# A change to a kernel

A Trainium2 kernel in Tile. Each change is traced through the code before it is run; then its result is given, and at the end why.

## The inputs

From the reference program:

~~~python
D_MODEL = 1024
BATCH = 1
SEQ = 512
DEPTH = 2
N_MIXERS = 2
N_ATTN_LAYERS = (DEPTH + 1) // 2
N_SSM_LAYERS = DEPTH // 2
HEAD_DIM = 64
ATTN_HEADS = D_MODEL // HEAD_DIM
ATTN_GROUPS = ((128, 1), (512, 4), (2048, 16))
N_ATTN_GROUPS = len(ATTN_GROUPS)
ATTN_WIDTH = ATTN_HEADS * HEAD_DIM
QKV_WIDTH = N_ATTN_GROUPS * 3 * ATTN_WIDTH
ALIBI_MAX_BIAS = 8.0
NEG_INF = -1e30
SSM_WIDTH = D_MODEL
SSM_GROUP_CH = 16
SSM_GROUPS = SSM_WIDTH // SSM_GROUP_CH
SSM_STATE = 64
SSM_DIRS = 2
SSM_DT_MIN = 1e-3
SSM_DT_MAX = 1e-1
FFN_HIDDEN = -(-8 * D_MODEL // (3 * 256)) * 256
NORM_EPS = 1e-6
kernel_name = "hybrid_dilated_attn_s5_encoder"
_drawn_inputs = setup_inputs
def setup_inputs(seed: int = 0) -> dict:
    key = jax.random.key(seed)
    ks = jax.random.split(key, 22)
    f32 = jnp.float32
    na, ns = N_ATTN_LAYERS, N_SSM_LAYERS
    g, p, c = SSM_GROUPS, SSM_STATE, SSM_GROUP_CH
    resid = (2 * DEPTH) ** -0.5
    def normal(k, shape, scale):
        return jax.random.normal(k, shape, f32) * scale
    def gain(k, shape):
        return 1.0 + 0.05 * jax.random.normal(k, shape, f32)
    return {
        "x": normal(ks[0], (BATCH, SEQ, D_MODEL), 1.0),
        "attn_norm": gain(ks[1], (na, D_MODEL)),
        "w_qkv": normal(ks[2], (na, D_MODEL, QKV_WIDTH), D_MODEL ** -0.5),
        "w_attn_out": normal(ks[3], (na, ATTN_WIDTH, D_MODEL), ATTN_WIDTH ** -0.5 * resid),
        "ssm_norm": gain(ks[4], (ns, D_MODEL)),
        "w_ssm_in": normal(ks[5], (ns, D_MODEL, SSM_WIDTH), D_MODEL ** -0.5),
        "a_re": -0.5 + 0.05 * jax.random.uniform(ks[6], (ns, SSM_DIRS, g, p), f32, -1.0, 1.0),
        "a_im": math.pi * jnp.arange(p, dtype=f32) + 0.05 * normal(ks[7], (ns, SSM_DIRS, g, p), 1.0),
        "log_dt": jax.random.uniform(ks[8], (ns, SSM_DIRS, g), f32,
                                     math.log(SSM_DT_MIN), math.log(SSM_DT_MAX)),
        "b_re": normal(ks[9], (ns, SSM_DIRS, g, p, c), (2 * c) ** -0.5),
        "b_im": normal(ks[10], (ns, SSM_DIRS, g, p, c), (2 * c) ** -0.5),
        "c_re": normal(ks[11], (ns, SSM_DIRS, g, c, p), p ** -0.5),
        "c_im": normal(ks[12], (ns, SSM_DIRS, g, c, p), p ** -0.5),
        "d_skip": normal(ks[13], (ns, SSM_WIDTH), 1.0),
        "w_glu": normal(ks[14], (ns, SSM_WIDTH, 2 * D_MODEL), SSM_WIDTH ** -0.5 * resid),
        "ffn_norm": gain(ks[15], (DEPTH, D_MODEL)),
        "w_ffn_in": normal(ks[16], (DEPTH, D_MODEL, 2 * FFN_HIDDEN), D_MODEL ** -0.5),
        "w_ffn_out": normal(ks[17], (DEPTH, FFN_HIDDEN, D_MODEL), FFN_HIDDEN ** -0.5 * resid),
        "final_norm": gain(ks[18], (D_MODEL,)),
    }
def setup_inputs(seed=0):
    import zlib
    import numpy as np
    out = dict(_drawn_inputs(seed))
    spreads = {}
    factors = {'attn_norm': 5.09,
     'ssm_norm': 32.164,
     'a_re': 200.0,
     'a_im': 2.877,
     'log_dt': 2.951,
     'b_re': 12.016,
     'b_im': 12.035,
     'c_re': 11.878,
     'c_im': 11.79,
     'ffn_norm': 4.906}
    for name, (base, spread) in spreads.items():
        noise = np.random.default_rng([zlib.crc32(name.encode()), seed]).standard_normal(out[name].shape)
        drawn = base * np.exp(spread * noise) if base else spread * noise
        out[name] = __import__('jax').numpy.asarray(drawn.astype(out[name].dtype))
    for name, factor in factors.items():
        out[name] = (out[name] * factor).astype(out[name].dtype)
    return out
~~~

## The kernel

This version passes the check below. Parts that the changes do not touch are left out, as marked.

~~~python
from contextlib import ExitStack
import numpy as np
import concourse.bass as bass
import concourse.tile as tile
from concourse import mybir
F32 = mybir.dt.float32
F32R = mybir.dt.float32r
ACTF = mybir.ActivationFunctionType
ALU = mybir.AluOpType
PSUM = bass.MemoryType.PSUM
P = 128
S = 512
D = 1024
KT = D // P
# ... lines 15 to 21 left out
def consts():
# ... lines 23 to 28 left out
        for T in range(2):
# ... lines 30 to 47 left out
    part = np.arange(128)
# ... lines 49 to 53 left out
def fv(ap):
    return ap.bitcast(F32)
class WStream:
# ... lines 57 to 60 left out
        self.lo_engine = k.nc.vector
# ... lines 62 to 80 left out
    def split_to(self, n):
        nc = self.k.nc
        while self.ns <= min(n, len(self.units) - 1):
            w = self.raw.pop(self.ns)
            a, b = w.shape[1], w.shape[2]
            hi = self.pool.tile([P, 1024], F32R, tag="whi", name="whi")
            lo = self.pool.tile([P, 1024], F32R, tag="wlo", name="wlo")
            hv, lv = (t[:, 0:a * b] for t in (hi, lo))
            wv = w.rearrange("p a b -> p (a b)")
            if self.ns in self.swap:
                src = w.rearrange("p a (g c) -> p a c g", c=16)
                h4, l4 = (t.rearrange("p (a c g) -> p a c g", a=a, c=16) for t in (hv, lv))
                nc.scalar.activation(out=h4, in_=src, func=ACTF.Copy)
                self.lo_engine.tensor_tensor(out=l4, in0=src, in1=fv(h4), op=ALU.subtract)
            else:
                nc.scalar.activation(out=hv, in_=wv, func=ACTF.Copy)
                self.lo_engine.tensor_tensor(out=lv, in0=wv, in1=fv(hv), op=ALU.subtract)
            self.hl[self.ns] = tuple(t.rearrange("p (a b) -> p a b", a=a) for t in (hv, lv))
            self.ns += 1
    def get(self, ahead=None):
        n = self.n
        self.n += 1
        self.load_to(n + self.la)
        self.split_to(n + (self.sa if ahead is None else ahead))
        return self.hl.pop(n)
# ... lines 106 to 130 left out
    def tile(self, shape, dt, tag, name):
        pool, tag = self.pools[self.n % len(self.pools)]
        self.n += 1
        return pool.tile(shape, dt, tag=tag, name=name)
# ... lines 135 to 140 left out
class Tables:
# ... lines 142 to 144 left out
        self.nc, self.a, self.ident, self.pool = k.nc, a, ident, pool
        self.rho, self.spare, self.ext = rho, [], None
# ... lines 147 to 153 left out
        self.z, self.C = {}, {}
# ... lines 155 to 160 left out
    def t(self, n, shape, bufs=1, tag=None):
# ... lines 162 to 170 left out
    def exp(self, x, out, em1=None):
        V = self.V
# ... lines 173 to 175 left out
        t, t2 = self.ext
        sc = [t[:, 128 * i:128 * i + n[0]] for i in range(4)]
        xc, nf, r, p = sc
        V.tensor_scalar(out=xc, in0=x, scalar1=-87.0, scalar2=88.0, op0=ALU.max, op1=ALU.min)
        V.tensor_scalar(out=nf, in0=xc, scalar1=self.LOG2E, scalar2=self.MAGIC, op0=ALU.mult, op1=ALU.add)
        V.tensor_scalar(out=nf, in0=nf, scalar1=self.MAGIC, scalar2=None, op0=ALU.subtract)
        V.scalar_tensor_tensor(out=r, in0=nf, scalar=-0.693359375, in1=xc, op0=ALU.mult, op1=ALU.add)
        V.scalar_tensor_tensor(out=r, in0=nf, scalar=2.12194440e-4, in1=r, op0=ALU.mult, op1=ALU.add)
        f = [1.0, 1.0 / 2, 1.0 / 6, 1.0 / 24, 1.0 / 120, 1.0 / 720, 1.0 / 5040]
        V.tensor_scalar(out=p, in0=r, scalar1=f[6], scalar2=None, op0=ALU.mult)
# ... lines 186 to 188 left out
        V.tensor_scalar(out=ii, in0=nf, scalar1=127.0, scalar2=8388608.0, op0=ALU.add, op1=ALU.mult)
# ... lines 190 to 193 left out
        V.scalar_tensor_tensor(out=out, in0=p, scalar=1.0, in1=p2, op0=ALU.add, op1=ALU.mult)
    def sincos(self, x, s, c, cm1):
        V = self.V
# ... lines 197 to 202 left out
        V.tensor_scalar(out=k_, in0=x, scalar1=1.0 / two_pi, scalar2=self.MAGIC, op0=ALU.mult, op1=ALU.add)
        V.tensor_scalar(out=k_, in0=k_, scalar1=self.MAGIC, scalar2=None, op0=ALU.subtract)
        V.scalar_tensor_tensor(out=r, in0=k_, scalar=-P1, in1=x, op0=ALU.mult, op1=ALU.add)
        V.scalar_tensor_tensor(out=r, in0=k_, scalar=-P2, in1=r, op0=ALU.mult, op1=ALU.add)
        V.scalar_tensor_tensor(out=r, in0=k_, scalar=-P3, in1=r, op0=ALU.mult, op1=ALU.add)
        V.tensor_scalar(out=r, in0=r, scalar1=0.25, scalar2=None, op0=ALU.mult)
        V.tensor_tensor(out=y2, in0=r, in1=r, op=ALU.mult)
        fs = [-1.0 / 6, 1.0 / 120, -1.0 / 5040, 1.0 / 362880]
        fc = [-1.0 / 2, 1.0 / 24, -1.0 / 720, 1.0 / 40320, -1.0 / 3628800]
        V.tensor_scalar(out=p, in0=y2, scalar1=fs[3], scalar2=None, op0=ALU.mult)
        for f in fs[2::-1]:
            V.scalar_tensor_tensor(out=p, in0=p, scalar=f, in1=y2, op0=ALU.add, op1=ALU.mult)
        V.scalar_tensor_tensor(out=s, in0=p, scalar=1.0, in1=r, op0=ALU.add, op1=ALU.mult)
        V.tensor_scalar(out=p, in0=y2, scalar1=fc[4], scalar2=None, op0=ALU.mult)
        for f in fc[3::-1]:
            V.scalar_tensor_tensor(out=p, in0=p, scalar=f, in1=y2, op0=ALU.add, op1=ALU.mult)
        V.tensor_scalar(out=c, in0=p, scalar1=1.0, scalar2=None, op0=ALU.add)
# ... lines 220 to 225 left out
    def loads(self):
        nc, a = self.nc, self.a
        self.ld = self.pool.tile([P, 512], F32, tag="tm2", name="ld")[0:64, 0:256].rearrange("p (i d s) -> p i d s", i=2, d=2)
# ... lines 229 to 241 left out
    def params(self):
        nc = self.nc
        ops = []
        V = self.V = Later(nc.vector, ops)
        ps = self.psb.tile([P, 2, 64], F32, tag="b", name="aps2")
# ... lines 247 to 249 left out
        are, aim, dt = (ps_[:, 64 * i:64 * i + 64] for i in range(3))
# ... lines 251 to 254 left out
        V.tensor_tensor(out=zz[:, 0:64], in0=are, in1=dt, op=ALU.mult)
        V.tensor_scalar(out=zz[:, 64:128], in0=zz[:, 0:64], scalar1=8.0, scalar2=None, op0=ALU.mult)
# ... lines 257 to 260 left out
        V.tensor_tensor(out=th[:, 0:64], in0=aim, in1=dt, op=ALU.mult)
# ... lines 262 to 276 left out
        V.tensor_tensor(out=pw[0][:, 0, :], in0=ez[:, 0:64], in1=cs[:, 0:64], op=ALU.mult)
        V.tensor_tensor(out=pw[1][:, 0, :], in0=ez[:, 0:64], in1=sn[:, 0:64], op=ALU.mult)
        t1 = self.scratch("pt1", 512)
        t1, t2, iv, lm1 = t1[:, 0:256], t1[:, 256:320], t1[:, 320:384], t1[:, 384:448]
        V.tensor_tensor(out=lm1, in0=em[:, 0:64], in1=cs[:, 0:64], op=ALU.mult)
        V.tensor_tensor(out=lm1, in0=lm1, in1=cm[:, 0:64], op=ALU.add)
        V.tensor_tensor(out=iv, in0=are, in1=are, op=ALU.mult)
        V.tensor_tensor(out=t2, in0=aim, in1=aim, op=ALU.mult)
        V.tensor_tensor(out=iv, in0=iv, in1=t2, op=ALU.add)
        V.reciprocal(out=iv, in_=iv)
# ... lines 287 to 315 left out
        self.Z = self.t("Z", [2, 4, 15, 16])
# ... lines 317 to 333 left out
        ps = self.psb.tile([P, 2, 128], F32, tag="b", name="cps")
        for i in range(2):
            nc.tensor.transpose(ps[:, i, :], ct[:, i].rearrange("p d s -> p (d s)"), self.ident)
        self.C[T] = self.t("C", [2, 8, 16], 2)
        nc.scalar.activation(out=self.C[T].rearrange("p i g c -> p i (g c)"), in_=ps, func=ACTF.Copy)
    def elem_ph(self, T, i):
# ... lines 340 to 343 left out
        lo = [self.AB[:, j, :, 0, 8 * T:8 * T + 8].rearrange("p k (g o) -> p g o k", o=1).to_broadcast(sh) for j in range(2)]
        hi = [self.AB[:, j, :, 1, 8 * T:8 * T + 8].rearrange("p k (g o) -> p g k o", o=1).to_broadcast(sh) for j in range(2)]
# ... lines 346 to 356 left out
        nc, V = self.nc, self.nc.vector
# ... lines 358 to 372 left out
    def elem_out(self, T, s):
        tt = self.nc.gpsimd.tensor_tensor
        g0 = 8 * T + 4 * s
        C = self.C[T][:, :, 4 * s:4 * s + 4]
# ... lines 377 to 382 left out
    def elem_z(self, T, s, i):
        nc = self.nc
        B, C = self.B[T, s], self.C[T][:, :, 4 * s:4 * s + 4]
# ... lines 386 to 392 left out
        ps = self.psb.tile([P, 2, 2, 128], F32, tag="b", name="tps")
# ... lines 394 to 399 left out
        ps = self.psb.tile([P, 240], F32, tag="b", name="eps")
# ... lines 401 to 422 left out
    def pieces(self):
# ... lines 424 to 433 left out
        for T in range(KT):
# ... lines 435 to 452 left out
def build(tc, a, out):
# ... lines 454 to 462 left out
    def qk_units(p, lo=0, hi=7):
# ... lines 464 to 484 left out
    for half in range(2):
# ... lines 486 to 494 left out
        for part in range(2):
# ... lines 496 to 505 left out
    LATE = range(4, KT)
# ... lines 507 to 516 left out
    with ExitStack() as ctx:
        left = ctx.enter_context(tc.tile_pool(name="const", bufs=1, side="left"))
        wpool = ctx.enter_context(tc.tile_pool(name="w", bufs=3, side="left"))
        right = ctx.enter_context(tc.tile_pool(name="hT", bufs=1, side="right"))
        ctx.enter_context(tc.manual_schedule())
        ws = WStream(k, units, swap, wpool, 3, 2)
# ... lines 523 to 527 left out
        ident = cst[:, 1032:1160]
# ... lines 529 to 536 left out
        def norm_tile(pool, i, m, src_psum=None):
            src = hT[m] if src_psum is None else src_psum
            hi = pool.tile([P, S], F32R, tag=f"hi{m}", name=f"xhi{m}")
            lo = pool.tile([P, S], F32R, tag=f"lo{m}", name=f"xlo{m}")
# ... lines 541 to 563 left out
        Xp = xs.enter_context(tc.tile_pool(name="X", bufs=1, side="right"))
# ... lines 565 to 568 left out
        at, atp = ExitStack(), ExitStack()
        ap_ = at.enter_context(tc.tile_pool(name="attn", bufs=1, side="left"))
        pss = atp.enter_context(tc.tile_pool(name="pss", bufs=2, space=PSUM))
        pst = atp.enter_context(tc.tile_pool(name="pst", bufs=2, space=PSUM))
# ... lines 573 to 591 left out
        for g, r0 in ((a["ssm_norm"], 0), (a["ffn_norm"], 8)):
# ... lines 593 to 596 left out
        def gain_cols(i):
            n, c0 = (8, 24)[i], (0, 8)[i]
            gp = pst.tile([P, S], F32, tag="pt", name="gtp")[:, 0:n]
# ... lines 600 to 659 left out
        def gemm_a(X, dst, wl=None, ks=range(KT), start=True, stop=True, hook=None):
            hi, lo = wl if wl is not None else ws.get()
            ks = list(ks)
            for kt in ks:
                if hook and kt == hook[0]:
                    hook[1]()
                for j, (w, x) in enumerate(((hi, X[kt][0]), (hi, X[kt][1]), (lo, X[kt][0]))):
                    nc.tensor.matmul(dst, w[:, kt, :], x, start=(start and kt == ks[0] and j == 0),
                                     stop=(stop and kt == ks[-1] and j == 2))
                bg.tick(3 * MM)
# ... lines 670 to 681 left out
                ps = pool.tile([P, S], F32, tag=tag, name="gps")
# ... lines 683 to 745 left out
        def emit_v(blk):
            for g in (1, 2):
                V = ap_.tile([P, 4, 4, 2, 64], F32R, tag=f"VB{g}", name=f"VB{g}")
                ps = [psg.tile([P, 2, 256], F32, tag="g", name="vps") for _ in range(2)]
                wl = [ws.get(), ws.get(ahead=1)]
                for rp in range(2):
                    for half in range(2):
                        hi, lo = wl[half]
# ... lines 754 to 763 left out
                        if rp == 1 and half == 0 and (g == 1 or blk == 0):
                            ws.split_to(ws.n + 1)
                    for r in (2 * rp, 2 * rp + 1):
                        pv = ps[rp][:, r % 2, :].rearrange("p (h e) -> p h e", e=64)
                        nc.scalar.activation(out=V[:, r, :, 0, :], in_=pv, func=ACTF.Copy, scale=rsc[:, r:r + 1])
                        nc.vector.scalar_tensor_tensor(out=V[:, r, :, 1, :], in0=pv, scalar=rsc[:, r:r + 1],
                                                       in1=fv(V[:, r, :, 0, :]), op0=ALU.mult, op1=ALU.subtract)
                if g == 2 and blk:
                    ws.split_to(ws.n + 1)
# ... lines 773 to 784 left out
        def sc1(h, bp):
            c = head(h)
            p, e = h // 2, h % 2
            QA, QB, QL = qk[p]["Q"]
# ... lines 789 to 804 left out
        def sc2(p, rp):
            cc = [head(2 * p + e) for e in range(2)]
            q = qk[p]
            pp = [pss.tile([P, 2, 256], F32, tag="s", name="sps") for e in range(2)]
            for j in range(2):
                r = 2 * rp + j
                cs = slice(r * 128, (r + 1) * 128)
                for i, (nq, nk) in enumerate((("q2", "k2"), ("q3", "k3"))):
                    for e in range(2):
                        rows = slice(64 * e, 64 * e + 64)
                        nc.tensor.matmul(pp[e][:, j, 128 * i:128 * i + 128], q[nq][rows, cs], q[nk][rows, cs],
                                         start=True, stop=True)
            for e, c in enumerate(cc):
                for j in range(2):
                    r = 2 * rp + j
                    nc.vector.tensor_tensor_reduce(out=c.P2[:, r, :], in0=pp[e][:, j, :], in1=dist23,
# ... lines 821 to 830 left out
        def weigh(h, part):
# ... lines 832 to 834 left out
            if part == 0:
# ... lines 836 to 840 left out
            elif part == 1:
                for k_ in range(2):
                    o = slice(4 * k_, 4 * k_ + 4)
                    nc.vector.tensor_tensor(out=w[:, o], in0=st[:, 16 + 4 * (1 - k_):20 + 4 * (1 - k_)], in1=st[:, o], op=ALU.subtract)
                nc.vector.tensor_scalar(out=w, in0=w, scalar1=80.0, scalar2=None, op0=ALU.min)
                nc.scalar.activation(out=w, in_=w, func=ACTF.Exp)
            elif part == 2:
# ... lines 848 to 854 left out
            else:
                for j in range(4):
                    nc.scalar.activation(out=c.P1[:, j, :], in_=c.P1[:, j, :], func=ACTF.Copy, scale=w[:, j:j + 1])
        def tr(h, t):
            c = head(h)
            ps = pst.tile([P, S], F32, tag="pt", name="ptp")
            if t < 2:
                pv = ps.rearrange("p (t r b i) -> p t r b i", t=2, r=4, b=2)
                for u in range(2):
                    m = 2 * t + u
                    bs = ((m, 1), (m + 1, 0)) if m < 3 else ((0, 0), (3, 1))
                    for x, (b, half) in enumerate(bs):
                        nc.tensor.transpose(pv[:, u, :, x, :], c.P1[:, b, half * 128:half * 128 + 128], ident)
            else:
                for u in range(2):
                    r = 2 * (t - 2) + u
                    for g in range(2):
                        nc.tensor.transpose(ps[:, u * 256 + g * 128:u * 256 + g * 128 + 128],
                                            c.P2[:, r, g * 128:g * 128 + 128], ident)
            PT = ap_.tile([P, 2, S], F32R, tag="PT", name="PT", bufs=3)
            nc.scalar.activation(out=PT[:, 0, :], in_=ps, func=ACTF.Copy)
            nc.vector.tensor_tensor(out=PT[:, 1, :], in0=ps, in1=fv(PT[:, 0, :]), op=ALU.subtract)
            c.PT[t] = PT
        def pv(h, t):
# ... lines 879 to 883 left out
            PT = c.PT.pop(t)
# ... lines 885 to 901 left out
            if t == 1:
                t1 = t1x[64 * e:64 * e + 64]
                nc.scalar.activation(out=t1, in_=c.o[64:128, :, 0:256], func=ACTF.Copy)
                nc.vector.tensor_tensor(out=t1, in0=c.o[0:64, :, 256:512], in1=t1, op=ALU.add)
                nc.vector.tensor_tensor(out=oT[p][64 * e:64 * e + 64, :].rearrange("p (b c) -> p b c", b=2),
                                        in0=c.o[0:64, :, 0:256], in1=t1, op=ALU.add)
# ... lines 908 to 912 left out
        def W(h):
            return [(c, lambda i=i: weigh(h, i)) for i, c in enumerate((1500, 1000, 1500, 1200))]
# ... lines 915 to 917 left out
        def mix(x, y):
            n = min(len(x), len(y))
            return [p for q in zip(x, y) for p in q] + x[n:] + y[n:]
        def scores(h):
            w, x = W(h), A(h + 1)
            v = W(h + 1)
            return A(h) + [w[0], x[0], w[1], x[1], w[2], v[0], w[3], v[1]]
        def values(h):
            return mix(B(h), W(h + 1)[2:]) + B(h + 1)
        spans = [[], [], scores(0) + values(0), scores(2) + values(2), scores(4), values(4), scores(6) + values(6),
                 scores(8), values(8), scores(10) + values(10), scores(12), values(12) + A(14)[0::2],
                 A(14)[1::2] + W(14)[:1] + A(15)]
        for st, pieces in zip(plan, spans):
            if st[0] == "qk":
                bg.span(pieces, 24 * MM * (st[3] - st[2]))
                emit_qk(*st[1:])
            else:
                bg.span(pieces, 96 * MM)
# ... lines 936 to 938 left out
        def sq_add(m, acc):
            sq = Yp.tile([P, S], F32, tag="sq", name="sq", bufs=1)
            if m == 0:
                nc.gpsimd.tensor_tensor(out=acc, in0=hT[m], in1=hT[m], op=ALU.mult)
            else:
                nc.gpsimd.tensor_tensor(out=sq, in0=hT[m], in1=hT[m], op=ALU.mult)
                nc.gpsimd.tensor_tensor(out=acc, in0=acc, in1=sq, op=ALU.add)
        def rs_begin(acc, pool, tag):
            ps = pool.tile([P, S], F32, tag=tag, name="msps")
            for r in range(4):
                nc.tensor.matmul(ps[:, r:r + 1], acc[:, r * 128:(r + 1) * 128], ones, start=True, stop=True)
            r_ = left.tile([P, 4], F32, tag="rcol", name="rcol", bufs=2)
            rs_col(ps[:, 0:4], r_)
            return r_
        def rs_end(r_, pool, tag):
            rB = left.tile([P, S], F32, tag="rsB", name="rsB2", bufs=1)
            rs_bcast(pool, tag, r_, rB)
            return rB
        XO = {}
        def xo(m, eng):
            hi = Xp.tile([P, S], F32R, tag=f"hi{m}", name=f"ohi{m}")
            lo = Xp.tile([P, S], F32R, tag=f"lo{m}", name=f"olo{m}")
            nc.scalar.activation(out=hi, in_=oT[m], func=ACTF.Copy)
            eng.tensor_tensor(out=lo, in0=oT[m], in1=fv(hi), op=ALU.subtract)
            XO[m] = (hi, lo)
        w, v = W(14), W(15)
        tailp = [w[1], v[0], w[2], v[1], w[3]] + values(14)
        for m in range(KT - 1):
            xo(m, nc.gpsimd if m else nc.vector)
            if m < 5:
                tailp.pop(0)[1]()
        first = []
        bg.span(tailp, 4 * (KT - 1) * 3 * MM - 3500)
        for m in range(4):
            wl = ws.get(ahead=min(1, 3 - m))
            ps = (psg, psg, pss, pss)[m].tile([P, S], F32, tag="ggss"[m], name="aps")
            if m == 0:
                for i, parts in enumerate((((0, 0), (1, 0)), ((0, 1),))):
                    for kt in range(KT - 1):
                        if (i, kt) == (0, 2):
                            after()
                        for w, x in parts:
                            nc.tensor.matmul(ps, wl[w][:, kt, :], XO[kt][x], start=(i, kt, w) == (0, 0, 0), stop=False)
                        bg.tick((2 - i) * MM)
            else:
                gemm_a(XO, ps, wl=wl, ks=range(KT - 1), stop=False)
            if m + 3 < 4:
                wk = ap_.tile([P, S], F32R, tag="q2", name="wk", bufs=2)[:, 0:256].rearrange("p (l c) -> p l c", l=2)
                for l in range(2):
                    nc.gpsimd.tensor_copy(wk[:, l, :], fv(wl[l][:, KT - 1, :]))
                wl = [wk[:, l:l + 1, :] for l in range(2)]
            first.append((wl, ps))
        bg.span([], 1)
        xo(KT - 1, nc.vector)
        for wl, ps in first:
            for j, (w, x) in enumerate(((0, 0), (0, 1), (1, 0))):
                nc.tensor.matmul(ps, wl[w][:, wl[w].shape[1] - 1, :], XO[KT - 1][x], start=False, stop=(j == 2))
        at.close()
        Yp = ctx.enter_context(tc.tile_pool(name="Y", bufs=1, side="left"))
        f0 = ExitStack()
        acc = Yp.tile([P, S], F32, tag="acc", name="acc", bufs=1)
        tbx = ExitStack()
        tb = tbx.enter_context(tc.tile_pool(name="tab", bufs=1, side="left"))
        dram = ctx.enter_context(tc.tile_pool(name="dram", bufs=1, space=bass.MemoryType.DRAM))
        tabs = Tables(k, a, cst, ident, tb, dram, left.tile([P, 64], F32, name="rho"))
        tabs.loads()
        total = (KT - 5) * 24 * MM - 48 * MM + 2 * (HALF * 2 * 24 + KT * HALF * 3) * MM * 0.925
        Y = []
        for m in range(KT):
            if m == 4:
                atp.close()
                psf = Cycle(((psg, "g"),) * 2 + ((f0.enter_context(tc.tile_pool(name="psf", bufs=2, space=PSUM)), "f"),) * 2)
                psb = f0.enter_context(tc.tile_pool(name="psb", bufs=2, space=PSUM))
                tabs.ptm = f0.enter_context(tc.tile_pool(name="ptm", bufs=1, space=PSUM))
                tabs.pbb = f0.enter_context(tc.tile_pool(name="pbb", bufs=1, space=PSUM))
                tabs.psb = psb
                bg.span(tabs.pieces(), total)
            if m < 4:
                ps = first[m][1]
                ws.split_to(ws.n + min(m, 1))
            else:
                ps = psf.tile([P, S], F32, tag="f", name="aps")
                bg.hold = m == KT - 1
                gemm_a(XO, ps)
                bg.hold = False
            nc.vector.tensor_tensor(out=hT[m], in0=ps, in1=hT[m], op=ALU.add)
            Y.append(norm_tile(Yp, 1, m))
            sq_add(m, acc)
        os_.close()
        xs.close()
        def ffn_in(hp, ep, psp, X, st, lo_, hi_, off, hid, pool_mult):
            def evac(j, gp, up):
                rB = st["rB"]
                g = ep.tile([P, S], F32, tag="g", name="g", bufs=2)
                u = ep.tile([P, S], F32, tag="u", name="u", bufs=2)
                nc.vector.tensor_tensor(out=g, in0=gp, in1=rB, op=ALU.mult)
                nc.scalar.activation(out=g, in_=g, func=ACTF.Silu)
                nc.vector.tensor_tensor(out=u, in0=up, in1=rB, op=ALU.mult)
                eng = nc.gpsimd if pool_mult else nc.vector
                eng.tensor_tensor(out=u, in0=u, in1=g, op=ALU.mult)
                hi = hp.tile([P, S], F32R, tag=f"hh{j - off}", name="hh")
                lo = hp.tile([P, S], F32R, tag=f"hl{j - off}", name="hl")
                nc.scalar.activation(out=hi, in_=u, func=ACTF.Copy)
                nc.vector.tensor_tensor(out=lo, in0=u, in1=fv(hi), op=ALU.subtract)
                hid[j] = (hi, lo)
            late = []
            for j in range(lo_, hi_):
                gp = psp.tile([P, S], F32, tag="f", name="gps2")
                if st["rB"] is None and not late:
                    up = psp.tile([P, S], F32, tag="f", name="ups")
                    both = [(ws.get(ahead=1), gp), (ws.get(ahead=1), up)]
                    bg.hold = True
                    for wl, o in both:
                        gemm_a(X, o, wl=wl, ks=range(KT - 1), stop=False)
                    r_ = rs_begin(*st["acc"])
                    for wl, o in both:
                        gemm_a(X, o, wl=wl, ks=[KT - 1], start=False)
                    bg.hold = False
                    late.append((j, gp, up))
                    continue
                def finish():
                    st["rB"] = rs_end(r_, *st["acc"][1:])
                    evac(*late.pop())
                gemm_a(X, gp, hook=(2, finish) if late else None)
                up = psp.tile([P, S], F32, tag="f", name="ups")
                gemm_a(X, up)
                evac(j, gp, up)
        def silu_state(acc, pool, tag):
            return {"rB": None, "acc": (acc, pool, tag)}
        hp0 = f0.enter_context(tc.tile_pool(name="hid0", bufs=1, side="right"))
        e0 = f0.enter_context(tc.tile_pool(name="e0", bufs=1, side="right"))
        st = silu_state(acc, psb, "b")
        hid = {}
        Z = []
        acc2 = Yp.tile([P, S], F32, tag="acc", name="acc2", bufs=1)
        ld = {}
        tbx2 = []
        def load_tab(T, *names):
            for n in names:
                shape, src = {"Ti": ([8, 2, 128], tabs.TinD[T]), "ph": ([2, S], tabs.PhD[T]), "Bt": ([2, 8, 128], tabs.BD[T]),
                              "Mt": ([8, 128], tabs.MD[T].rearrange("l c g x -> (l c) g x"))}[n]
                t = tbx2[0].tile([P] + shape, F32, tag=n, name=n, bufs=2)
                nc.sync.dma_start(out=t, in_=src)
                ld.setdefault(T, {})[n] = t
        stx = ExitStack()
        for half in range(2):
            ffn_in(hp0, e0, psf, Y, st, half * HALF, (half + 1) * HALF, half * HALF, hid, False)
            for m in range(KT):
                ps = psf.tile([P, S], F32, tag="f", name="fps")
                hs_ = [hid[half * HALF + i] for i in range(HALF)]
                gemm_a(hs_[:8], ps, stop=False)
                gemm_a(hs_[8:], ps, ks=range(HALF - 8), start=False)
                if half == 0:
                    nc.vector.tensor_tensor(out=hT[m], in0=ps, in1=hT[m], op=ALU.add)
                else:
                    t = e0.tile([P, S], F32, tag="g", name="hn", bufs=2)
                    nc.vector.tensor_tensor(out=t, in0=ps, in1=hT[m], op=ALU.add)
                    nc.scalar.activation(out=hT[m].rearrange("p (h r j) -> p r h j", h=2, r=4),
                                         in_=t.rearrange("p (r j h) -> p r h j", h=2, r=4), func=ACTF.Copy)
                    Z.append(norm_tile(Yp, 2, m))
                    sq_add(m, acc2)
                if half == 1 and m == 3:
                    bg.span([], 1)
                    tbx.close()
                    tbx2.append(stx.enter_context(tc.tile_pool(name="stab", bufs=1, side="left")))
                if half == 1 and m >= 3 and m < 7:
                    load_tab((m - 3) // 2, *(("Mt", "Bt"), ("Ti", "ph"))[m % 2])
        f0.close()
# ... lines 1107 to 1114 stand in the diff
        for t in Us:
            nc.vector.memset(t[:, :, 0:1], 0.0)
            nc.vector.memset(t[:, :, 65:66], 0.0)
        rr = [sp.tile([P, 8, 64], F32, name=f"rr{i}") for i in range(2)]
        for t in rr:
            nc.vector.memset(t[:, :, 0:1], 0.0)
        xs_ = {}
        vt = {}
        def s_v(T, g):
            Ti = ld[T]["Ti"]
            U = Us[T % 3]
            if g == 0:
                vt[T] = pV.tile([P, 2, 8, 64], F32, tag="V", name="V")
            V = vt[T]
            us_ = (U[:, g, 0:64], bass.AP(tensor=U.tensor, offset=U.offset + 66 * g + 65, ap=[list(U.ap[0]), [-1, 64]]))
            for ri in range(2):
                for d in range(2):
                    nc.tensor.matmul(V[64 * d:64 * d + 64, ri, g, :], Ti[:, g, ri, 64 * d:64 * d + 64], us_[d],
                                     start=(g == 0), stop=(g == 7))
# ... lines 1134 to 1161 stand in the diff
                xx[T].append(x)
        xx = {}
        def s_R(T):
            R = []
            for i, x in enumerate(xx.pop(T)):
                r = sp.tile([P, 8, 64], F32, tag=f"x{i}", name=f"x{i}", bufs=1)
                nc.scalar.activation(out=r[0:64], in_=x[0:64].rearrange("p (g j) -> p g j", g=8), func=ACTF.Copy)
                b = x[64:128]
                nc.scalar.activation(out=r[64:128], func=ACTF.Copy,
                                     in_=bass.AP(tensor=b.tensor, offset=b.offset + 63, ap=[list(b.ap[0]), [64, 8], [-1, 64]]))
                R.append(r)
            xs_[T] = R
        yps = {}
        ysb = {}
        yT = {}
        def s_out(T, q):
            Bt, Mt = ld[T]["Bt"], ld[T]["Mt"]
            U = Us[T % 3]
            if q == 0:
                yps[T] = pY.tile([P, 4, 8, 16], F32, tag="y", name="yps")
            y = yps[T]
            R = xs_[T]
            for i in range(3):
                for gp in range(2):
                    g = q + 4 * gp
                    o = y[64 * gp:64 * gp + 64, q].rearrange("p l c -> p (l c)")
                    if i == 0:
                        nc.tensor.matmul(o, U[:, g, 1:65], Mt[:, g, :], start=True, stop=False)
                    else:
                        nc.tensor.matmul(o, R[i - 1][:, g, :], Bt[:, i - 1, g, :], start=False, stop=(i == 2))
        def s_gelu(T):
            if T % 2 == 0:
# ... lines 1194 to 1223 stand in the diff
            nc.vector.tensor_tensor(out=us[T], in0=ps, in1=rB, op=ALU.mult)
        def s_move(T, lo_=0, hi_=8):
# ... lines 1226 to 1278 stand in the diff
            for part in range(2):
                ps = p1.tile([P, S], F32, tag="f", name="pe")
                gemm_a(yT, ps, wl=tuple(w[:, :, part * 128:part * 128 + 128] for w in (hi, lo)), ks=range(4))
# ... lines 1282 to 1333 stand in the diff
            nc.vector.tensor_tensor(out=hT[m], in0=hT[m], in1=sg, op=ALU.add)
            X3.append(norm_tile(Yp, 3, m))
            sq_add(m, acc3)
        s0.close()
        stx.close()
        f1 = ExitStack()
        e1 = f1.enter_context(tc.tile_pool(name="e1", bufs=1, side="left"))
        hp1 = f1.enter_context(tc.tile_pool(name="hid1", bufs=1, side="left"))
        pA = [(f1.enter_context(tc.tile_pool(name=f"psA{i}", bufs=2, space=PSUM)), "f") for i in range(2)]
        pA = Cycle((pA[0], pA[0], pA[1], pA[1]))
        pB = f1.enter_context(tc.tile_pool(name="psB", bufs=1, space=PSUM))
        fn = a["final_norm"]
        hrow = [e1.tile([P, D], F32, name=f"hr{q}") for q in range(4)]
        def h_tr(q, half):
            ps = pB.tile([P, S], F32, tag=f"t{q}", name="hps")
            for i in range(4):
                m = half * 4 + i
                nc.tensor.transpose(ps[:, i * 128:(i + 1) * 128], hT[m][:, q * 128:(q + 1) * 128], ident)
            nc.scalar.activation(out=hrow[q][:, half * 512:half * 512 + 512], in_=ps, func=ACTF.Copy)
        st = silu_state(acc3, pB, "t0")
        hid = {}
        bg.span([(440, lambda q=q, h_=h_: h_tr(q, h_)) for q in range(4) for h_ in range(2)], HT * 48 * MM * 0.8)
        ffn_in(hp1, e1, pA, X3, st, 0, HT, 0, hid, True)
        bg.span([], 1)
        gfin = [Yp.tile([P, S], F32, tag=tg, name="gfin", bufs=1) for tg in ("acc", "sq")]
        for i in range(2):
            nc.scalar.dma_start(out=gfin[i], in_=bass.AP(tensor=fn.tensor, offset=fn.offset + i * S, ap=[[0, P], [1, S]]))
        ssum = cols[:, 32:40].rearrange("p (q h) -> p q h", q=4)
        ov = out.rearrange("(j l) d -> l j d", l=8)
        def fin_half(q, fh, ps):
            hv = hrow[q][:, fh * 512:fh * 512 + 512]
            nc.vector.tensor_tensor(out=hv, in0=ps, in1=hv, op=ALU.add)
            sq = e1.tile([P, S], F32, tag="g", name="fsq", bufs=2)
            nc.scalar.activation(out=sq, in_=hv, func=ACTF.Square, accum_out=ssum[:, q, fh:fh + 1])
            if fh == 0:
                nc.gpsimd.tensor_tensor(out=hv, in0=hv, in1=gfin[0], op=ALU.mult)
        def fin_tok(q):
# ... lines 1371 to 1380 left out
            nc.scalar.activation(out=h0, in_=h0, func=ACTF.Copy, scale=r_)
# ... lines 1382 to 1385 left out
        for fh in range(2):
            pool_, tg = ((pA, ["f"] * 4), (pB, ["t0", "t1", "t2", "t3"]))[fh]
            ps = [pool_.tile([P, S], F32, tag=tg[q], name="ops2") for q in range(4)]
            def mms(q, w, kp):
                for kk in range(2):
                    kt = 2 * kp + kk
                    xh, xl = (x[:, q * 128:(q + 1) * 128] for x in hid[kt])
                    for j, (x, ww) in enumerate(((xh, w[0]), (xh, w[1]), (xl, w[0]))):
# ... lines 1394 to 1396 left out
            for kp in range(NK - last):
                w = ws.get()
                for q in range(4):
                    mms(q, w, kp)
            if last:
                wl = [ws.get() for _ in range(last)]
                for q in range(4):
                    for i in range(last):
                        mms(q, wl[i], NK - last + i)
# ... lines 1406 to 1429 left out
~~~

## The check

Each version is built for the chip and then run in the instruction-level simulator with its race detector on. The run must end, and the outputs must be finite and agree with the reference within bounds. A version can fail by a data race, a semaphore race, a deadlock, NaN or inf, wrong values, a read of memory that it has not written, or a refusal by the build. The simulator fills memory that was never written with NaN and refuses most reads of bytes that still belong to an earlier tile. Tile gives a tile its slot at its first write; tiles of one tag take their slots in the order in which the code first writes them, while other ready work may be reordered; a deadlock over slots is found when the kernel is built.

## Change 1, to the kernel above

~~~diff
--- before.py
+++ after.py
@@ -1107,8 +1107,8 @@
         gs.close()
         s0 = ExitStack()
         sp = s0.enter_context(tc.tile_pool(name="ssm", bufs=1, side="right"))
-        pV = s0.enter_context(tc.tile_pool(name="psV", bufs=1, space=PSUM))
-        pY = s0.enter_context(tc.tile_pool(name="psY", bufs=2, space=PSUM))
+        pV = s0.enter_context(tc.tile_pool(name="psV", bufs=2, space=PSUM))
+        pY = s0.enter_context(tc.tile_pool(name="psY", bufs=1, space=PSUM))
         pT = s0.enter_context(tc.tile_pool(name="psT", bufs=1, space=PSUM))
         p1 = s0.enter_context(tc.tile_pool(name="ps1", bufs=2, space=PSUM))
         Us = [sp.tile([P, 576], F32, name=f"U{i}")[:, 0:528].rearrange("p (g j) -> p g j", g=8) for i in range(3)]
@@ -1134,28 +1134,29 @@
         def s_rho(T):
             v = tabs.rho[:, 8 * T:8 * T + 8].rearrange("p (g o) -> p g o", o=1)
             nc.scalar.activation(out=rr[T % 2][:, :, 1:64], in_=v.to_broadcast([P, 8, 63]), func=ACTF.Copy)
-        def s_scan(T):
+        def s_pre(T):
             ph = ld[T]["ph"]
             C, Sn = ph[:, 0, :], ph[:, 1, :]
             rho = rr[T % 2].rearrange("p g j -> p (g j)")
-            V = vt.pop(T)
-            Vr, Vi = (V[:, i].rearrange("p g j -> p (g j)") for i in range(2))
-            tl = lambda n, b=1: sp.tile([P, S], F32, tag=n, name=n, bufs=b)
+            Vr, Vi = (vt[T][:, i].rearrange("p g j -> p (g j)") for i in range(2))
             W = []
             for A_, B_, op in ((Vr, Vi, ALU.add), (Vi, Vr, ALU.subtract)):
-                t1, t2 = tl("t1", 2), tl("t2", 2)
+                t1, t2 = (sp.tile([P, S], F32, tag=n, name=n, bufs=2) for n in ("t1", "t2"))
                 nc.vector.tensor_tensor(out=t1, in0=A_, in1=C, op=ALU.mult)
                 nc.vector.tensor_tensor(out=t2, in0=B_, in1=Sn, op=ALU.mult)
                 nc.gpsimd.tensor_tensor(out=t1, in0=t1, in1=t2, op=op)
                 W.append(t1)
-            Q = []
-            for i in range(2):
-                q = W[i]
-                nc.vector.tensor_tensor_scan(out=q, data0=rho, data1=W[i], initial=0.0, op0=ALU.mult, op1=ALU.add)
-                Q.append(q)
+            for q, w in zip((Vr, Vi), W):
+                nc.vector.tensor_tensor_scan(out=q, data0=rho, data1=w, initial=0.0, op0=ALU.mult, op1=ALU.add)
+        def s_post(T):
+            ph = ld[T]["ph"]
+            C, Sn = ph[:, 0, :], ph[:, 1, :]
+            Q = [vt[T][:, i].rearrange("p g j -> p (g j)") for i in range(2)]
+            vt.pop(T)
             xx[T] = []
             for i, (A_, B_, op) in enumerate(((Q[0], Q[1], ALU.subtract), (Q[1], Q[0], ALU.add))):
-                x, t2 = Yp.tile([P, S], F32, tag=("sq", "acc")[i], name="xx", bufs=1), tl("t2", 2)
+                x = Yp.tile([P, S], F32, tag=("sq", "acc")[i], name="xx", bufs=1)
+                t2 = sp.tile([P, S], F32, tag="t2", name="t2", bufs=2)
                 nc.vector.tensor_tensor(out=x, in0=A_, in1=C, op=ALU.mult)
                 nc.vector.tensor_tensor(out=t2, in0=B_, in1=Sn, op=ALU.mult)
                 nc.gpsimd.tensor_tensor(out=x, in0=x, in1=t2, op=op)
@@ -1194,30 +1195,37 @@
                 ysb[T // 2] = sp.tile([P, 8, 2, 4, 16], F32, tag="ys", name="ys", bufs=1)
             nc.scalar.activation(out=ysb[T // 2][:, :, T % 2], in_=yps.pop(T).rearrange("p q l c -> p l q c"),
                                  func=ACTF.Gelu_apprx_tanh)
-        def s_tr(t2):
-            yt = pT.tile([P, 8, 2, 64], F32, tag="yt", name="yt")
-            for l in range(8):
-                nc.tensor.transpose(yt[:, l].rearrange("p g j -> p (g j)"),
-                                    ysb[t2][:, l].rearrange("p t q c -> p (t q c)"), ident)
-            for gp in range(2):
-                hi = sp.tile([P, 8, 64], F32R, name=f"yh{t2}{gp}")
-                lo = sp.tile([P, 8, 64], F32R, name=f"yl{t2}{gp}")
-                nc.scalar.activation(out=hi, in_=yt[:, :, gp, :], func=ACTF.Copy)
-                nc.vector.tensor_tensor(out=lo, in0=yt[:, :, gp, :], in1=fv(hi), op=ALU.subtract)
-                yT[2 * t2 + gp] = tuple(x.rearrange("p l j -> p (l j)") for x in (hi, lo))
-        def V_pieces(T):
+        def s_tr(t2, half):
+            yt = pT.tile([P, 4, 128], F32, tag="yt", name="yt")
+            y = ysb[t2].rearrange("p l t q c -> p l (t q c)")[:, 4 * half:4 * half + 4]
+            for l in range(4):
+                nc.tensor.transpose(yt[:, l], y[:, l], ident)
+            nc.scalar.activation(out=y, in_=yt, func=ACTF.Copy)
+            if half == 1:
+                y = ysb[t2].rearrange("p l t q c -> p l (t q c)")
+                for gp in range(2):
+                    hi = sp.tile([P, 8, 64], F32R, name=f"yh{t2}{gp}")
+                    lo = sp.tile([P, 8, 64], F32R, name=f"yl{t2}{gp}")
+                    nc.scalar.activation(out=hi, in_=y[:, :, 64 * gp:64 * gp + 64], func=ACTF.Copy)
+                    nc.vector.tensor_tensor(out=lo, in0=y[:, :, 64 * gp:64 * gp + 64], in1=fv(hi), op=ALU.subtract)
+                    yT[2 * t2 + gp] = tuple(x.rearrange("p l j -> p (l j)") for x in (hi, lo))
+        def s_V(T):
             s_rho(T)
-            p = [(350, lambda g=g: s_v(T, g)) for g in range(8)]
-            c, f = p[-1]
-            return p[:-1] + [(c, lambda: (f(), s_scan(T)))]
-        def O_pieces(T):
-            p = [(846, lambda q=q: s_out(T, q)) for q in range(4)]
-            c, f = p[-1]
-            r = p[:-1] + [(c, lambda: (f(), s_gelu(T)))]
-            return r
-        def run(pieces):
-            for c, f in pieces:
-                f()
+            for g in range(8):
+                s_v(T, g)
+            if T + 2 < KT:
+                load_tab(T + 2, "Ti")
+            s_pre(T)
+        def s_O(T):
+            for q in range(4):
+                s_out(T, q)
+            s_gelu(T)
+            if T + 3 < KT:
+                s_move(T + 3)
+            if T + 2 < KT:
+                load_tab(T + 2, "Mt", "Bt")
+        def s_ph(T):
+            load_tab(T + 2, "ph")
         us = {}
         def s_u(T, ps, rB):
             us[T] = sp.tile([P, S], F32, tag="u", name="u", bufs=2)
@@ -1226,53 +1234,15 @@
             for l in range(lo_, hi_):
                 nc.sync.dma_start(out=Us[T % 3][112 - 16 * l:128 - 16 * l, :, 1:65], in_=us[T][:, 64 * l:64 * l + 64])
         ws.lo_engine = nc.gpsimd
-        late = []
-        for T in range(KT):
-            if T == 2:
-                ps = pT.tile([P, 8, 2, 64], F32, tag="yt", name="sps2")[:, 0:4].rearrange("p a b c -> p (a b c)")
-            else:
-                ps = p1.tile([P, S], F32, tag="f", name="sps2")
-            if T == 0:
-                ps0, r0 = ps, []
-                gemm_a(Z, ps)
-                continue
-            if T == 1:
-                ps1 = ps
-                gemm_a(Z, ps, hook=(2, lambda: r0.append(rs_begin(acc2, pY, "y"))))
-                continue
-            if T == 2:
-                def first():
-                    r0.append(rs_end(r0.pop(), pY, "y"))
-                    for i, p_ in enumerate((ps0, ps1)):
-                        s_u(i, p_, r0[0])
-                        s_move(i)
-                gemm_a(Z, ps, hook=(1, first))
-                rB = r0[0]
-            else:
-                gemm_a(Z, ps)
-            run(late)
-            if T > 2:
-                s_R(T - 3)
-            late = []
-            s_u(T, ps, rB)
-            if T == 2:
-                s_move(T)
-            run(V_pieces(T - 2))
-            load_tab(T, "Ti")
-            if T > 2:
-                load_tab(T - 1, "ph")
-                run(O_pieces(T - 3))
-                s_move(T)
-                load_tab(T - 1, "Mt", "Bt")
-                if T % 2 == 0:
-                    late.append((0, lambda T=T: s_tr((T - 3) // 2)))
-        ws.lo_engine = nc.vector
-        early = []
-        def glu_early(pool, tag, ks=range(6), hook=None, **kw):
-            wl = ws.get(**kw)
-            ps = pool.tile([P, S], F32, tag=tag, name="pe")
-            gemm_a(yT, ps, wl=wl, ks=ks, stop=False, hook=hook)
-            early.append((wl, ps))
+        gps, rB = {}, []
+        def s_g(T, part=None, hook=None):
+            if part != 1:
+                gps[T] = (ws.get(), (pT if T == 2 else p1).tile([P, S], F32, tag="yt" if T == 2 else "f", name="sps2"))
+            wl, ps = gps[T]
+            ks = {None: range(KT), 0: range(KT // 2), 1: range(KT // 2, KT)}[part]
+            gemm_a(Z, ps, wl=wl, ks=ks, start=part != 1, stop=part != 0, hook=hook)
+        def s_su(T):
+            s_u(T, gps.pop(T)[1], rB[0])
         parts = {}
         def glu_part(m):
             hi, lo = ws.get()
@@ -1282,52 +1252,47 @@
                 t = Yp.tile([P, S], F32, tag=("hi", "lo")[part] + str(m), name="gpart")
                 nc.scalar.activation(out=t, in_=ps, func=ACTF.Copy)
                 parts[m, part] = t
-        ws.lo_engine = nc.gpsimd
-        s_R(KT - 3)
-        run(V_pieces(KT - 2))
-        load_tab(KT - 1, "ph")
-        glu_part(LATE[0])
-        run(O_pieces(KT - 3))
-        load_tab(KT - 1, "Mt", "Bt")
-        glu_part(LATE[1])
-        s_R(KT - 2)
-        run(V_pieces(KT - 1))
-        glu_part(LATE[2])
-        s_tr(2)
-        run(O_pieces(KT - 2))
+                yield
+        r0 = []
+        def first():
+            rB.append(rs_end(r0.pop(), pY, "y"))
+            for i in range(2):
+                s_su(i)
+                s_move(i)
+        def run(*fs):
+            for f in fs:
+                f[0](*f[1:])
+        fill = [glu_part(m) for m in LATE]
+        s_g(0)
+        s_g(1, hook=(2, lambda: r0.append(rs_begin(acc2, pY, "y"))))
+        s_g(2, hook=(1, first))
+        run((s_su, 2), (s_move, 2), (s_g, 3, 0), (s_V, 0), (s_g, 3, 1), (s_su, 3), (s_post, 0), (s_V, 1), (s_g, 4),
+            (s_ph, 0), (s_R, 0), (s_O, 0), (s_su, 4), (s_post, 1), (s_V, 2),
+            (s_g, 5, 0), (s_ph, 1), (s_g, 5, 1), (s_R, 1), (s_O, 1), (s_su, 5), (s_post, 2), (s_V, 3),
+            (s_tr, 0, 0), (s_ph, 2), (s_g, 6, 0), (s_tr, 0, 1), (s_R, 2), (s_post, 3), (s_g, 6, 1), (s_su, 6), (s_V, 4),
+            (s_O, 2), (s_ph, 3), (s_R, 3), (s_post, 4), (s_g, 7, 0), (s_O, 3), (s_g, 7, 1), (s_su, 7), (s_V, 5),
+            (s_tr, 1, 0), (s_ph, 4), (s_tr, 1, 1), (s_R, 4), (s_O, 4), (s_post, 5), (s_V, 6),
+            (next, fill[0]), (s_ph, 5), (next, fill[0]), (s_R, 5), (s_O, 5), (s_post, 6), (s_V, 7), (s_tr, 2, 0),
+            (next, fill[1]), (s_tr, 2, 1), (s_R, 6), (s_post, 7), (next, fill[1]), (s_O, 6), (next, fill[2]), (next, fill[2]))
         ws.lo_engine = nc.vector
-        glu_part(LATE[3])
-        s_R(KT - 1)
-        run(O_pieces(KT - 1))
-        glu_early(p1, "f", ahead=1)
-        s_tr(KT // 2 - 1)
-        glu_early(p1, "f", ahead=1)
+        run((s_R, 7), (s_O, 7), (next, fill[3]), (s_tr, 3, 0), (next, fill[3]), (s_tr, 3, 1))
         Yl = [yT[q] for q in range(KT)]
         acc3 = Yp.tile([P, S], F32, tag="acc", name="acc3", bufs=1)
         X3 = []
-        def glu_mm(pool, tag):
-            if early:
-                wl, ps = early.pop(0)
-                gemm_a(Yl, ps, wl=wl, ks=range(6, KT), start=False)
-                if early:
-                    ws.split_to(ws.n + 1)
+        for m in range(KT):
+            pp = pV.tile([P, 2, 8, 64], F32, tag="V", name="pg").rearrange("p i g j -> p i (g j)")
+            pp = [pp[:, i] for i in range(2)]
+            if m in LATE:
+                wl = ws.get()
+                for part in range(2):
+                    gemm_a(Yl[4:], pp[part], wl=tuple(w[:, :, part * 128:part * 128 + 128] for w in wl), ks=range(4))
+                    t = parts.pop((m, part))
+                    nc.vector.tensor_tensor(out=t, in0=pp[part], in1=t, op=ALU.add)
+                    pp[part] = t
             else:
-                ps = pool.tile([P, S], F32, tag=tag, name="pg")
-                gemm_a(Yl, ps)
-            return ps
-        for m in range(KT):
-            if m in LATE:
-                wl, pp = ws.get(), []
                 for part in range(2):
-                    ps = (pY, p1)[part].tile([P, S], F32, tag="yf"[part], name="pg")
-                    gemm_a(Yl[4:], ps, wl=tuple(w[:, :, part * 128:part * 128 + 128] for w in wl), ks=range(4))
-                    t = parts.pop((m, part))
-                    nc.vector.tensor_tensor(out=t, in0=ps, in1=t, op=ALU.add)
-                    pp.append(t)
-                pa, pg = pp
-            else:
-                pa = glu_mm(pY, "y")
-                pg = glu_mm(p1, "f")
+                    gemm_a(Yl, pp[part])
+            pa, pg = pp
             sg = sp.tile([P, S], F32, tag="u", name="sg", bufs=2)
             nc.scalar.activation(out=sg, in_=pg, func=ACTF.Sigmoid)
             nc.vector.tensor_tensor(out=sg, in0=pa, in1=sg, op=ALU.mult)
~~~

### Trace

1. The hunks, in order.
 - Hunk 1: `pV` goes from bufs 1 to 2 and `pY` from 2 to 1. Tag "V" is [P,2,8,64] fp32, 4 KiB, two banks.
 - Hunk 2: `s_scan` splits into `s_pre` and `s_post`. The scans write back into PSUM tile `vt[T]`; `s_post` reads it from there.
 - Hunk 3: `s_tr` works in halves on `yt` [P,4,128] (one bank) and copies the transposes back over `ysb`. New `s_V`, `s_O`, `s_ph`.
 - Hunk 4: the projection loop becomes `s_g`, `s_su` and a `run(...)` list.
 - Hunk 5: `glu_part` becomes a generator; `early` goes; the GLU loop takes both halves from a `pV` tile.

2. PSUM banks. Before: pV 1×2, pY 2×1, pT [P,8,2,64] = 4 KiB = 2, p1 2: eight. After: pV 2×2 = 4, pY 1, pT one bank, p1 2: eight. The `s_g(2)` tile with tag "yt" is [P,S], 2 KiB, one bank. The sum is exactly 16 KiB per partition, so it fits.

3. Scan into PSUM: `V.tensor_tensor_scan(out=q, data0=rho, data1=w, ...)` with q = Vr in PSUM, rho and w in SBUF. VectorE may write 4-byte dtypes to PSUM. Inputs rho and W are both SBUF at partition 0. In `s_pre` all four multiplies that read Vr and Vi precede the scans, so the overwrite is after the reads. In `s_post`, `in0=A_` is PSUM and `in1=C` SBUF: at most one PSUM tensor input. GpSimd touches t1, t2, x only, all SBUF. Each half of V is one bank; the operands are legal.

 Scan order: before, q was W in place. Now W stays as an input and q is distinct memory. Values are equal. rho's column 0 is zeroed per g, so the chain restarts.

4. Does `vt.pop(T)` matter? Q views are taken before. Slot release depends on accessors; last readers are in `s_post(T)`. V(T+2) uses the slot of T at first write.
 Order: s_V0, s_post0, s_V1, post1, V2, post2, V3, post3, V4, post4, V5, post5, V6, post6, V7, post7. Each V comes after the previous post, so slots suffice.

5. The matmul accumulation in `s_v`: `start=(g == 0)` per d and ri, and the other g in the same bank. The two d halves lie in partitions 0-63 and 64-127, different quadrants. With g=0 clearing the bank × quadrants and later g's overwriting on clear bits, the scan's prior data in the bank is harmless: VectorE does not set bits, and the next user's g=0 start clears. The Trainium skill's PSUM page states both. Closed.

6. Reuse of `ld` tables, bufs 2 per tag. Initially `load_tab((m-3)//2, ...)`: m=3 gives m%2=1, so ("Ti","ph") for T=0; m=4 ("Mt","Bt") for 0; m=5 Ti, ph for 1; m=6 Mt, Bt for 1.
 `s_V(T)` loads Ti(T+2) after s_v(T), into T's slot, before s_pre(T): last Ti reader is s_v. Good.
 `s_O(T)` loads Mt, Bt (T+2) after s_out(T). Good.
 `s_ph(T)` loads ph(T+2) into the slot of ph(T), last read in `s_post(T)`. List: V0, post0, V1, ..., s_ph0 after post0: yes. V2 needs ph2: s_ph0 comes before s_V2: yes. s_ph1 follows post1 and precedes V3. s_ph2 follows post2, precedes V4. s_ph3 follows post3 and precedes V5. s_ph4 follows post4, precedes V6. s_ph5 follows post5, precedes V7. All present.
 Mt(T): s_O(T) for T≥2 needs s_O(T-2) before: O0, O1, O2, O3, O4, O5, O6, O7 in order. Good.

7. `Us`, three slots fixed, `Us[T % 3]`. `s_move(T+3)` writes U[T%3] after s_out(T). It needs us[T+3] from `s_su(T+3)` earlier. O0 moves 3: s_su 3 appears before O0: yes. O1 moves 4: s_su 4 must precede O1. It does: "(s_su, 4), (s_post, 1)" comes before "(s_O, 1)". O2 moves 5: su5 before: yes. O3 moves 6: su6 before s_O 2. O4 moves 7: su7 before. V(T) reads U(T): V3 needs move 3 from O0: O0 precedes V3. V4 needs O1: precedes. V5 needs O2: order "(s_O,2) ... (s_V,5)": yes. V6 needs O3: yes. V7 needs O4: yes.
 Is U[T%3] read only by s_v(T) and s_out(T)? Yes, in the printed lines.

8. "u" tag, bufs 2: us[T] written in s_u, read by s_move. us(T+2) takes the slot of us(T), so it is enough that its move is traced earlier. su0, move0, su1, move1, su2, move2, su3, then O0 moves 3, su4, then O1 moves 4, su5 (slot of 3, moved), V3, su6 (slot of us4, moved in O1), O2 moves 5, su7 (slot of 5), fine. Between su3 and O0: su4 comes after O0. Good. Then "sg" uses "u" too, after.

9. `s_g` PSUM: p1 "f", bufs 2. g0, g1 in p1; g2 in pT; g3 in p1 at slot of g0, read by s_su(0) in `first`, which is traced as a hook inside s_g(2) at kt=1. g3 after. g4 takes g1's. g5's first write (slot of g3): su3 before. g6 slot g4: su4 before. g7 slot g5: su5 before. glu_part tiles after su6 and su7. Closed.
 pT "yt", bufs 1: g2 read by s_su 2 before s_tr. Each s_tr half copies out in itself. s_g(6,0) sits between the halves, using p1: no conflict.
 pY "y", bufs 1: `rs_begin(acc2, pY, "y")` in s_g(1) hook; `rs_col` reads; then `rs_end` in `first` with pool pY. How many "y" tiles rs_bcast opens is in left-out lines; the passing code gave it two slots. In the ffn path with psB, `silu_state(acc3, pB, "t0")` uses bufs 1 for tag "t0" with both rs_begin and rs_end, so one slot per call pair suffices. Then yps[T] in s_O(T), released by s_gelu(T). One slot holds.

10. x tags: `s_post` makes x in "sq" and "acc" of Yp, bufs 1. xx(T) read in s_R(T). It is enough that post(T+1) follows s_R(T). List: post0, ..., s_R0, O0, post1, R1, post2, R2, post3, R3, post4, R4, post5, R5, post6, R6, post7, R7. Good. And "acc" at post0: acc2 holds it; acc2 is read by rs_begin in s_g(1), earlier. Good. "sq" last used by sq_add.

 R tiles x0, x1, bufs 1: it is enough that s_R(T+1) follows s_O(T), since s_out(T) reads R(T). List: R0, O0, R1, O1, R2, post3, ..., O2, ph3, R3, post4, O3, R4, O4, R5, O5, R6, post7, O6, R7, O7. Good.

11. ysb: `if T % 2 == 0` creates "ys" with bufs 1. ys(t2+1) first written in s_gelu(2(t2+1)); both s_tr(t2, ·) must precede. s_tr 0,0 and 0,1 before s_O 2: yes. s_tr 1,0 and 1,1 precede O4: yes. s_tr 2 halves follow O5 and precede O6: yes. s_tr 3 after O7. Good.
 Does s_tr(0) follow O1? yes. s_tr 1 follows O3: yes.

12. Layout in `s_tr`. The ysb tile is [P,8,2,4,16], free index (l, t, q, c). Rearranged to "p l (t q c)", [P,8,128], contiguous. Transpose of y[:, l] gives yt[(t q c), l, token partition], with (gp j) along the free dim: formerly `yt[:, l].rearrange("p g j -> p (g j)")`, so same 128 columns. Copy-back writes y for the half, after reads of its own half only; half 1 reads rows 4..7. Transposed halves do not overlap. Then hi/lo from y[:, :, 64gp:64gp+64]: same values. Input in0 is SBUF, in1 fv(hi) SBUF, both at partition 0. F32 copy is exact.
 The `y[:, l]` where y is an AP slice [:, 4*half:4*half+4] with l indexed: shape [P,128]. Matches `yt[:, l]`.

13. The weight stream. Units order is fixed in left-out lines; the swap set names units. Old consumption: eight s_g gets, then glu_part for LATE[0..3], then glu_early two gets (m=0 pa, pg), then Yl loop. New: `wl, ps = ws.get(), ...` in s_g: gets 0..7 in order T=0..7, then glu_part 4..7, then the loop for m<4 pa, pg, then m LATE. Same order.
 The weight tile lifetime: pool "w" bufs 3, la 3, sa 2. `get` at n splits up to n+2. tags "whi", "wlo" with bufs 3: the tile of unit n+2 first written at get(n) takes unit n-1's slot; it is enough that that unit's matmuls are traced before. In s_g(T, 0) then (T,1): get(T) at part 0; next get (T+1) comes after part 1? List: g3,0, V0, g3,1, g4; g5,0..g5,1; g6,0..g6,1; g7,0..g7,1. Yes. 
 `glu_part`: the first `next` gets the unit and runs part 0, the second runs part 1 and stops at its `yield`, so no StopIteration. Each fill index has its two calls before the next index begins, so units 4 to 7 stay in order and a unit is finished before the next get.

14. Are the glu_part inputs ready? `gemm_a(yT, ..., ks=range(4))` reads yT[0..3], made by s_tr 0,1 and 1,1; both precede `(next, fill[0])`. Its output tags "hi4".."lo7" held Z; the last reader, s_g(7, 1), is earlier. `Yl` is built after s_tr 3,1, so all eight keys exist.

15. rho: `rr[T % 2]` is rewritten by s_rho(T) after s_pre(T-2), its last reader. Tags "t1" and "t2", bufs 2: `s_pre` uses two of each, W holds both t1 tiles until the scans, and t2 tiles die on GpSimd before the next pair in trace order. SBUF pools gain no tag.

16. GLU loop. `pp` is a tile of tag "V", each half its own bank, so a `start` in bank 1 leaves bank 0's bits alone. Slot m takes m-2's, whose readers (Sigmoid, the multiply, or the adds with `parts`) are traced before. In the multiply, pa is PSUM and sg SBUF. For LATE, `pp[part] = t` puts both in SBUF, and norm_tile overwrites "hi"/"lo" of m only after those reads. The first two pV tiles follow s_post 6 and 7. `acc3` follows s_R 7, the last reader of the x in "acc".

17. Names: `rB` is now a list, and `s_su` reads `rB[0]`, appended in `first` before its first use. `first` pops gps[0] and gps[1], both set. Closed for the printed uses.

18. Weighing. The riskiest new access is the scan output in PSUM, read later by `s_post`. It is closed by `for q, w in zip((Vr, Vi), W)` standing after all reads, by one PSUM input per instruction, and by `s_V` of T+2 coming after `s_post` of T. The next riskiest is the overwrite of `ysb`, closed by half 1 touching only rows 4 to 7. No fault was found; what remains is the left-out body of `rs_bcast` on a single "y" slot, which the one-slot "t0" use supports. The forecast is a pass.

Verdict before the run: it passes the check (chance of passing: 88 in 100).

### Result

The version passed the check. It also gave the right result on a Trainium2 chip.

## Why change 1 passed

A near version deadlocked:

~~~text
DeadlockException: Deadlock detected!
Tile ys_10415 (needed by I-10416, InstActivation from kernel.py::1196) is waiting for a slot of tag 'ys' (without tag= or offset=, a tile's tag is its name) of pool 'ssm' (bufs=1); all of that tag's slots are held by ys_10218.
Tile ph_10527 (needed by I-10528, InstDMACopy from kernel.py::1081) is waiting for a slot of tag 'ph' (without tag= or offset=, a tile's tag is its name) of pool 'stab' (bufs=2); all of that tag's slots are held by ph_10232, ph_10382.
If the tiles on a line above must be live at the same time, raise bufs= for their tag or give some of them another tag.
  line 1391, in kernel: with tile.TileContext(nc) as tc:
~~~

From that version to this one:

~~~diff
--- before.py
+++ after.py
@@ -1272,5 +1272,5 @@
             (s_tr, 0, 0), (s_ph, 2), (s_g, 6, 0), (s_tr, 0, 1), (s_R, 2), (s_post, 3), (s_g, 6, 1), (s_su, 6), (s_V, 4),
             (s_O, 2), (s_ph, 3), (s_R, 3), (s_post, 4), (s_g, 7, 0), (s_O, 3), (s_g, 7, 1), (s_su, 7), (s_V, 5),
-            (s_tr, 1, 0), (s_ph, 4), (s_R, 4), (s_O, 4), (s_tr, 1, 1), (s_post, 5), (s_V, 6),
+            (s_tr, 1, 0), (s_ph, 4), (s_tr, 1, 1), (s_R, 4), (s_O, 4), (s_post, 5), (s_V, 6),
             (next, fill[0]), (s_ph, 5), (next, fill[0]), (s_R, 5), (s_O, 5), (s_post, 6), (s_V, 7), (s_tr, 2, 0),
             (next, fill[1]), (s_tr, 2, 1), (s_R, 6), (s_post, 7), (next, fill[1]), (s_O, 6), (next, fill[2]), (next, fill[2]))
~~~

The order of calls in `run(...)` is the easiest thing to break, because tag "ys" has `bufs=1`. `s_gelu(T)` opens a new `ysb[T // 2]` at every even T, and `s_tr(t2, half)` still reads and rewrites the old tile. Both halves of `s_tr(1, ·)` must therefore stand before `s_O(4)`. The passing list has `(s_tr, 1, 0), (s_ph, 4), (s_tr, 1, 1), (s_R, 4), (s_O, 4)`.

The near version had `(s_R, 4), (s_O, 4), (s_tr, 1, 1)`. Its `s_gelu(4)` needs the only slot, while `s_tr(1, 1)`, still to come, uses the tile that holds it. The message fits: `ys_10415`, needed by an `InstActivation`, waits on `ys_10218`. The message does not give the T of each tile; `ys_10415` is likely T=4's.

The second line, `ph_10527` held by `ph_10232` and `ph_10382`, is likely a consequence: the load in `s_ph(5)` needs the slot whose reader `s_post(5)` stands after the blocked gelu. One rule at work is the check's: a tile takes its slot at its first write, and tiles of one tag are first written in code order; the other is that of `tc.manual_schedule()`, under which each engine issues its instructions in the order in which the kernel wrote them. The ScalarE copy in `s_tr(1, 1)` is traced after that gelu and, as the deadlock shows, was not moved ahead of it. The other pairs hold too: `s_tr(0, 1)` is before `s_O(2)`, and `s_tr(2, 1)` before `s_O(6)`.

The trace in hindsight. Step 11 decided it: "s_tr 1,0 and 1,1 precede O4: yes" is exactly the order that the near version broke. Step 6 covers the "ph" slots named in the message's second line: "s_ph5 follows post5, precedes V7". Step 1 places the `run(...)` list in hunk 4; it stands in hunk 5, and no conclusion rests on that. The recounts hold: banks 4+1+1+2 = 8, two `next` calls per `fill` entry, and each `s_post(T)` before `s_V(T + 2)`. Step 9 rested on the left-out body of `rs_bcast` with one "y" slot, and step 13 on the left-out order of the units; the result settles both for this build. The chip run also supports the scan output in PSUM, traced in step 3.

To carry over. When a hand-ordered call list splits a step into halves, check for every tag with `bufs=1` that all halves reading the old tile stand before the call that first writes the next tile of that tag.
